# A change to a kernel

A Trainium2 kernel in raw Bass. Each change is traced through the code before it is run; then its result is given, and at the end why.

## The inputs

From the reference program:

~~~python
D_MODEL = 1024
BATCH = 1
SEQ = 256
DEPTH = 2
N_A_LAYERS = DEPTH // 2
N_B_LAYERS = DEPTH - N_A_LAYERS
CONV_WIDTH = 31
DIFF_HEADS = 8
DIFF_HEAD_DIM = 64
DIFF_V_DIM = 2 * DIFF_HEAD_DIM
ROT_DIM = DIFF_HEAD_DIM // 4
ROPE_THETA = 500000.0
Q_BLOCK = 128
MEM_TOKENS = 256
MEM_HEADS = 4
MEM_HEAD_DIM = D_MODEL // MEM_HEADS
FFN_HIDDEN = -(-(8 * D_MODEL) // (3 * 256)) * 256
RMS_EPS = 1e-6
LN_EPS = 1e-5
SUBLN_EPS = 1e-5
DEPTH_2 = 1
HEAD_DIM = 64
N_HEADS = D_MODEL // HEAD_DIM
NSA_HEADS = N_HEADS // 2
SWA_HEADS = N_HEADS - NSA_HEADS
NSA_KV = 2
NSA_GROUP = NSA_HEADS // NSA_KV
SWA_KV = 2
SWA_GROUP = SWA_HEADS // SWA_KV
MIX_WIDTH = (NSA_HEADS + SWA_HEADS) * HEAD_DIM
SWA_WINDOW = 128
NSA_WINDOW = 512
CMP_LEN = 32
CMP_STRIDE = 16
CMP_HIDDEN = 256
SLC_BLOCK = 64
SLC_TOPK = 16
NSA_BRANCHES = 3
BAND_QBLOCK = 128
SLC_QCHUNK = 64
D_FF = 2816
CONV_WIDTH_2 = 3
ROPE_THETA_2 = 10000.0
NEG = -1e30
BIG = 1e9
IN_WIDTH = int(sum(IN_SIZES))
def setup_inputs(seed=0):
    out = dict(first_inputs(seed))
    for name, value in second_inputs(seed + 1).items():
        if name != "x":
            out[name + "_2"] = value
    return out
def setup_inputs(seed=0):
    import zlib
    import numpy as np
    out = dict(_drawn_inputs(seed))
    spreads = {}
    factors = {'norm_mix': 3.047,
     'norm_mem': 8.0,
     'conv_b_pw1': 4.466,
     'conv_ln_b': 3.877,
     'kv_norm': 3.374,
     'diff_lambda_q1': 3.781,
     'diff_lambda_k1': 5.542,
     'diff_lambda_q2': 2.847,
     'diff_lambda_k2': 5.1,
     'diff_subln_g': 3.686,
     'swa_sinks_2': 4.062,
     'conv_b_2': 3.345}
    for name, (base, spread) in spreads.items():
        noise = np.random.default_rng([zlib.crc32(name.encode()), seed]).standard_normal(out[name].shape)
        drawn = base * np.exp(spread * noise) if base else spread * noise
        out[name] = __import__('jax').numpy.asarray(drawn.astype(out[name].dtype))
    for name, factor in factors.items():
        out[name] = (out[name] * factor).astype(out[name].dtype)
    return out
~~~

## The kernel

This version passes the check below. Parts that the changes do not touch are left out, as marked.

~~~python
import concourse.bass as bass
from concourse import mybir
from contextlib import ExitStack, contextmanager
import math
import numpy as np
F32 = mybir.dt.float32
F32R = mybir.dt.float32r
BF16 = mybir.dt.bfloat16
I32 = mybir.dt.int32
U32 = mybir.dt.uint32
ALU = mybir.AluOpType
ACT = mybir.ActivationFunctionType
AX_X = mybir.AxisListType.X
P = 128
D = 1024
S = 256
NT = S // P
DC = D // P
FF = 2816
FC = FF // P
KC = 8
MB = 256
# ... lines 23 to 38 left out
RMS_EPS, LN_EPS, SUBLN_EPS = 1e-6, 1e-5, 1e-5
# ... lines 40 to 42 left out
HALF = KC // 2
# ... lines 44 to 52 left out
T0, G0, L0 = {}, {}, {}
_t = _g = _l = 0
for _name, _nt, _ng in PLAN:
    T0[_name], G0[_name], L0[_name] = _t, _g, _l
# ... lines 57 to 82 left out
class Chain:
    def __init__(self, eng, sem):
        self.eng, self.sem, self.base, self.k, self.i, self.per = eng, sem, 0, 0, None, 0
    def link(self, ins):
        self.wait(self.mark(ins))
        return ins
# ... lines 89 to 93 left out
        at = self.base + k
        self.eng.wait_ge(self.sem, at if self.i is None else self.i * self.per + at)
    @contextmanager
    def loop(self, n, per, start=0):
        self.base += self.k
        self.k = 0
        if n - start == 1:
            yield start
            assert self.k == per, (self.k, per)
            self.base += per
        else:
            with self.eng.Fori(start, n) as i:
                self.i, self.per = i, per
                self.base -= start * per
                yield i
                assert self.k == per, (self.k, per)
                self.i = None
            self.base += n * per
        self.k = 0
@contextmanager
def loop(eng, n, start=0):
    if n - start == 1:
        yield start
    else:
        with eng.Fori(start, n) as i:
            yield i
class Steps:
    def __init__(self, sem, steps):
        self.sem, self.first, self.n = sem, {}, dict(steps)
        total = 0
# ... lines 124 to 126 left out
    def at(self, name, k=None):
        return self.first[name] + (self.n[name] if k is None else k)
def build(nc, weights, consts, x_in, mem_in, positions, out):
    ctx = ExitStack()
    with ctx:
        def sb(name, shape, dt=F32, where=ctx):
            return where.enter_context(nc.sbuf_tensor(name, shape, dt))
        def sem(name):
            return ctx.enter_context(nc.semaphore(name))
        raw = [sb(f"raw{j}", [P, KC, MB]) for j in range(2)]
        whi = [sb(f"whi{j}", [P, KC, MB], F32R) for j in range(2)]
        wlo = [sb(f"wlo{j}", [P, KC, MB], F32R) for j in range(2)]
        X = sb("X", [P, DC, S])
        SQ = sb("SQ", [P, DC, S])
        with ExitStack() as shared:
            Hhi, Hlo = sb("Hhi", [P, DC, S], F32R, shared), sb("Hlo", [P, DC, S], F32R, shared)
# ... lines 143 to 146 left out
        MEM = sb("MEM", [P, DC, S])
        EW = sb("EW", [P, 2, 2, 2 * S])
        FH = sb("FH", [P, FC, S], F32R)
        with ExitStack() as shared:
            KVr = sb("KVr", [P, 4 * DC, S], F32R, shared)
        MKV = sb("MKV", [P, 4 * DC, S])
# ... lines 153 to 160 left out
        rt = sb("rt", [P, 4, 16])
# ... lines 162 to 171 left out
        with ExitStack() as shared:
            FL = sb("FL", [P, FC, S], F32R, shared)
# ... lines 174 to 190 left out
        MG = MKV[:, 16:24, :]
        M2 = MKV[:, 0:8, :]
        gain_rows = {"g_post2": MEM[:, 4:8, :], "g_fpost2": MEM[:, 0:4, :]}
        sums_of = sb("sums_of", [P, 3, NT, 4])
        total = sb("total", [P, NT])
        SUMS = {"post2": 0, "fpre2": 1, "fpost2": 2}
        acc = [ctx.enter_context(nc.psum_tensor(f"acc{j}", [P, 2, S], F32)) for j in range(2)]
        sc = ctx.enter_context(nc.psum_tensor("sc", [P, 4, 2 * S], F32))
        tp = ctx.enter_context(nc.psum_tensor("tp", [P, 2 * S], F32))
        st = ctx.enter_context(nc.psum_tensor("st", [P, 2 * S], F32))
        tap_sums = sc[:, 0, 0:S], sc[:, 1, 0:S]
        turned_of = [PT, MEM[:, 0:4, :].rearrange("p (b a) s -> p b (a s)", b=2)]
        halves = lambda bank: bank.rearrange("p (a b) -> p a b", a=2)
        late_part = {2: halves(sc[:, 2, :]), 3: halves(sc[:, 3, :])}
        out_sums = [halves(sc[:, 0, :]), halves(sc[:, 1, :]), acc[0][:, :, :], acc[1][:, :, :]]
        out_weights = [(whi[0], wlo[0]), (whi[1], wlo[1]), (Hhi, Hlo),
# ... lines 207 to 213 stand in the diff
        head_loaded = [sem(f"head_loaded{p}") for p in range(3)]
        hi_head, lo_head = sem("hi_head"), sem("lo_head")
        ones_ready = sem("ones_ready")
        chunks_summed, ln_joined = sem("chunks_summed"), sem("ln_joined")
        part_done, part_taken, mix_out = sem("part_done"), sem("part_taken"), sem("mix_out")
        held_loaded = [sem(f"held_loaded{j}") for j in range(2)]
        hi_out, lo_dve = sem("hi_out"), sem("lo_dve")
        tile_done, acc_free = sem("tile_done"), sem("acc_free")
        s_given, s_taken, s_sq, s_h = sem("given"), sem("taken"), sem("sq_ready"), sem("h_ready")
        stat_ready, rt_ready, spread_ready, st_used = (sem(n) for n in ("stat_ready", "rt_ready", "spread_ready", "st_used"))
        gain_loaded, first_tap, late_free = sem("gain_loaded"), sem("first_tap"), sem("late_free")
        tokens_ready, hid_turned, hid_copied = sem("tokens_ready"), sem("hid_turned"), sem("hid_copied")
        s_done, nb_ready, exp_done, p_ready = sem("s_done"), sem("nb_ready"), sem("exp_done"), sem("p_ready")
        t_done, pt_ready, pv_done = sem("t_done"), sem("pt_ready"), sem("pv_done")
        rot_used, turned_zero = sem("rot_used"), sem("turned_zero")
        partner_in = [sem(f"partner_in{j}") for j in range(3)]
        consts_ready, conv_done, hid_ready, cmp_mm, cmp_ready = (sem(n) for n in ("consts_ready", "conv_done", "hid_ready", "cmp_mm", "cmp_ready"))
        x_final, out_done, u_ready = sem("x_final"), sem("out_done"), sem("u_ready")
        pairs_joined = sem("pairs_joined")
        rows_scaled = sem("rows_scaled")
        rows_loaded, x_turned, h_turned = sem("rows_loaded"), sem("x_turned"), sem("h_turned")
        prod_ready, prod_used, conv_share = sem("prod_ready"), sem("prod_used"), sem("conv_share")
        dve_chain, act_chain, pool_chain = sem("dve_chain"), sem("act_chain"), sem("pool_chain")
        given = Steps(s_given, [("lam", 1), ("ln_sq", 4), ("ln", 4), ("rope", 1), ("gu0", 11), ("sub", 4), ("gu1", 11),
                                ("z", 2), ("post", 4), ("up2", 22)])
        taken = Steps(s_taken, [("x0", 4), ("lam", 1), ("pw1", 4), ("ln", 4), ("pw2", 4), ("rope", 1),
                                ("attn_mem0", 4), ("memo0", 4), ("gu0", 22), ("down0", 4), ("sub", 4), ("diffo", 4),
# ... lines 241 to 247 stand in the diff
        NORMS = ["mix0", "ln_mu", "ln_var", "mem0", "ffn0", "attn1", "sub", "mem1", "ffn1", "final", "pre2", "out2"]
        N0 = {name: k for k, name in enumerate(NORMS)}
        RT = {"sub": 0, "out2": 1, "attn1": 2, "pre2": 3, "post2": 1, "fpre2": 0, "fpost2": 2}
        IN_COLUMNS = ["sub", "fpre2"]
        SQ_OF = {"mix0": "mix0", "ln_var": "ln", "mem0": "pw2", "ffn0": "memo0", "attn1": "down0", "mem1": "diffo", "ffn1": "memo1",
                 "final": "down1", "pre2": "down1"}
# ... lines 254 to 257 left out
        ROT_SLOT = {"diffk": 8, "diffq": 0, "win": 0}
        APART = {"diffk": 8, "diffq": 8, "win": 2}
        def rot_chunks(name, k):
            return 1 if T0[name] + k == SWA_KEYS else 2
        KC_SLOT, Q_SLOT, KS_SLOT, KW_SLOT, KSW_SLOT, VC_SLOT = 0, 2, 10, 11, 12, 14
# ... lines 263 to 298 left out
        def nsa_units():
            units = []
            for n, c in enumerate((4, 5, 6, 7)):
                for qt in range(NT):
                    nk = (qt + 1) * P
                    u = dict(kind="swa", scale=NSA_SCALE, keys=nk, group=n, slot=Q_SLOT + c, S=[], T=[], PV=[], qt=qt, c=c,
                             last=qt == NT - 1)
# ... lines 306 to 319 left out
            for n, c in enumerate((0, 1, 2, 3)):
                for qt in range(NT):
                    units.append(dict(kind="nsa", scale=NSA_SCALE, keys=(qt + 1) * P, group=4 + n, slot=Q_SLOT + c, qt=qt, c=c,
                                      last=qt == NT - 1))
            return units
        ATTN = {"attn_mem0": mem_units(0), "attn_diff": diff_units(), "attn_mem1": mem_units(1),
# ... lines 326 to 415 left out
        def _(pe):
            ident = C("ident")
            def three(dst, w, wl, x, xl, first, last):
                pe.matmul(dst, w, x, start=first, stop=False)
                pe.matmul(dst, w, xl, start=False, stop=False)
                return pe.matmul(dst, wl, x, start=False, stop=last)
            def tile_in(t):
                pe.wait_ge(lo_dve, t + 1)
# ... lines 424 to 452 left out
            def columns(j, xhi, xlo, m, ks=range(KC), turned=False, first=True, last=True, to=None, width=MB):
                o = slice(m * P, (m + 1) * P)
                for k in ks:
                    w, wl, x, xl = whi[j][:, k, :], wlo[j][:, k, :], xhi[:, k, :], xlo[:, k, :]
# ... lines 457 to 464 left out
            def stage(name, xhi, xlo, turned=False, source=None, norm_name=None, before_pair=None):
                start = 0
                to = first_acc if norm_name else None
                if source is not None:
# ... lines 469 to 473 left out
                    if h.n[source] == 4:
                        for p in range(4):
                            if before_pair:
                                before_pair(p)
                            pe.wait_ge(s_h, h.at(source, p + 1))
# ... lines 479 to 485 left out
                    else:
                        pe.wait_ge(s_h, h.at(source))
                        for m in range(2):
                            mm = columns(0, xhi, xlo, m, to=to)
                    mm.then_inc(tile_done, 1)
                    def stats(of, src=SQ):
                        if of in joined.first:
                            pe.wait_ge(pairs_joined, joined.at("pre2", 3) if of == "final" else joined.at(of))
                        else:
                            pe.wait_ge(s_sq, sq.at(SQ_OF[of]))
# ... lines 496 to 499 left out
                    pe.wait_ge(acc_free, G0[name] + 2)
                    columns(1, xhi, xlo, 0)
                    columns(1, xhi, xlo, 1).then_inc(tile_done, 1)
# ... lines 503 to 508 left out
                for begin, end in spans:
                  if begin == end:
                      continue
                  with loop(pe, end, begin) as i:
                    for j in range(2):
                        tile_in(2 * i + (L0[name] + j))
                        pe.wait_ge(acc_free, 2 * i + (G0[name] + j + (0 if norm_name and begin == 1 and j == 0 else 1)))
# ... lines 516 to 522 stand in the diff
                        j = (3 * g + part) % 2
                        ks = range(8 * part, min(8 * part + 8, FC))
                        tile_in(6 * i + (L0[name] + 3 * g + part))
                        for some in (ks[:4], ks[4:]):
                            if follow:
                                pe.wait_ge(s_h, h.at(source, some[-1] // 2 + 1))
# ... lines 529 to 540 stand in the diff
                group(0, 0, follow=True)
# ... lines 542 to 547 stand in the diff
                for k in range(chunks):
                    if ready:
                        ready(k)
                    mm = pe.matmul(st[:, 0:S], ones[:, :], src[:, k, :], start=k == 0, stop=k == chunks - 1)
                mm.then_inc(stat_ready, 1)
            def to_tokens(name):
                pe.wait_ge(st_used, N0[name] + 1)
                pe.wait_ge(acc_free, G0[{"attn1": "diffk", "pre2": "win"}[name]] + 3)
                for tt in range(NT):
                    mm = pe.matmul(st[:, tt:tt + 1], R[0:1, tt * P:(tt + 1) * P], ones[0:1, 0:1], start=True, stop=True)
                mm.then_inc(tokens_ready, 1)
            def group_stats(name, g):
                norm_name, columns_of = {"attn_diff": ("sub", lambda slot: slot), "attn_nsa": ("out2", lambda slot: slot // 4)}[name]
                slot = [u["slot"] for u in ATTN[name] if u["group"] == g][0] - (Q_SLOT if name == "attn_nsa" else 0)
                pe.wait_ge(s_sq, sq.at(name, g + 1))
                if g == 0:
                    pe.wait_ge(st_used, N0[norm_name])
# ... lines 565 to 577 left out
            def cmp_scores(n):
                banks = [sc[:, 2 * (n % 2) + m, 0:P].rearrange("p (c t k) -> p c t k", c=4, t=2) for m in range(2)]
# ... lines 580 to 613 left out
            def attention(name, steps={}, between={}, between_step=None):
                units, u0 = ATTN[name], U0[name]
                summed = 8 if "mem" in name else 0
# ... lines 617 to 703 left out
            for layer, before in ((0, "pw2"), (1, "diffo")):
                stage(f"memq{layer}", Hhi, Hlo, source=before, norm_name=f"mem{layer}")
                pe.wait_ge(acc_free, G0[f"attn_mem{layer}"] + 2)
                attention(f"attn_mem{layer}")
                stage(f"memo{layer}", Ohi, Olo, source=f"attn_mem{layer}")
                stage(f"gu{layer}", Hhi, Hlo, source=f"memo{layer}", norm_name=f"ffn{layer}")
                down(f"down{layer}", f"gu{layer}")
                if layer == 1:
                    break
# ... lines 713 to 719 stand in the diff
                                                13: (2, 0), 15: (2, 1), 17: (2, 2), 18: (2, 3)},
                          between_step=late_keys)
                for part in range(4):
                    late_keys(3, part)
                pe.wait_ge(late_free, 4)
                spread("sub", [(2 * hd + tt, sc[:, hd // 2, (hd % 2) * S + tt * P:][:, 0:P])
# ... lines 726 to 729 left out
            pe.wait_ge(acc_free, G0["win"] + 7)
            columns(0, Hhi, Hlo, 0).then_inc(tile_done, 1)
            tile_in(L0["win"] + 7)
            pe.wait_ge(acc_free, G0["win"] + 8)
            for m in range(2):
                mm = columns(1, Hhi, Hlo, m)
            mm.then_inc(tile_done, 1)
            to_tokens("pre2")
            tile_in(L0["winv"])
            pe.wait_ge(acc_free, G0["winv"] + 1)
            for m in range(2):
                mm = columns(0, Hhi, Hlo, m, turned=True, width=WIDTHS[SWA_VALUES])
            mm.then_inc(tile_done, 1)
            def hidden_part(n):
                kv, j = n // 2, (T0["cmp"] + n) % 2
                if n % 2 == 0:
                    pe.wait_ge(s_h, h.at("z", kv + 1))
                    if kv:
                        pe.wait_ge(mix_out, 1)
                    else:
                        pe.wait_ge(acc_free, G0["win"] + 8 + 2)
# ... lines 751 to 755 left out
                mm.then_inc(tile_done, 1)
# ... lines 757 to 787 left out
                tile_in(L0["wout"] + t)
# ... lines 789 to 807 left out
            def nsa_part(t):
                if t < 2:
                    pe.wait_ge(exp_done, LAST_UNIT + 1)
                elif t == 2:
                    pe.wait_ge(acc_free, G0["wout"] + 2)
                else:
                    pe.wait_ge(pt_ready, LAST_UNIT + 1)
                if t == 0:
                    pe.wait_ge(s_h, h.at("outn"))
                heads_part(t, (0, 1, 2, 3), out_sums[t]).then_inc(tile_done, 1)
            attention("attn_nsa", {5: turn_hidden, 7: compressed, 8: lambda: pe.wait_ge(cmp_ready, 1),
# ... lines 819 to 822 left out
            def turn_x(p):
                if p < 2:
                    pe.wait_ge(acc_free, G0["wout"] + p + 3)
# ... lines 826 to 831 left out
            def turn_sum(p):
                pe.wait_ge(s_given, given.at("post", p + 1))
# ... lines 834 to 843 left out
            pe.wait_ge(pt_ready, LAST_UNIT + 1)
            for t in range(1, 4):
                nsa_part(t)
            for p in range(4):
                turn_x(p)
# ... lines 849 to 855 stand in the diff
            def split(load, j, done=None, between=None, width=MB):
                act.wait_ge(raw_loaded[j], load)
                if done is not None:
                    act.wait_ge(tile_done, done)
                act.activation(whi[j][:, 0:HALF, 0:width], raw[j][:, 0:HALF, 0:width], ACT.Copy).then_inc(hi_out, 1)
                if between:
                    between()
                act.activation(whi[j][:, HALF:KC, 0:width], raw[j][:, HALF:KC, 0:width], ACT.Copy).then_inc(hi_out, 1)
            def out_weight_half(t, half):
                tt = T0["wout"] + t
                k = slice(half * HALF, (half + 1) * HALF)
                if not half:
                    act.wait_ge(raw_loaded[t % 2], 16 * (tt // 2 + 1))
                    act.wait_ge(tile_done, T0["wins"] + 1)
                act.activation(out_weights[t][0][:, k, :], raw[t % 2][:, k, :], ACT.Copy).then_inc(hi_out, 1)
            def ahead(name, i, per, k, last=False, between=None):
                t = T0[name] + k
                if not last and not (isinstance(i, int) and per * i + t + 2 in WHOLE_TILES):
                    split(16 * (per // 2) * i + 16 * (t // 2 + 2), (T0[name] + k) % 2, per * i + (t + 1), between,
                          WIDTHS.get(t + 2, MB) if isinstance(i, int) and i == 0 else MB)
            def acc_out(name, g):
                act.wait_ge(acc_free, g + (G0[name] + 3))
# ... lines 878 to 881 left out
            def gcol(name):
                return lambda c: cst[:, bass.ds(c + C0[name][0], 1)] if not isinstance(c, int) else C(name, c, 1)
            def pair(t, c):
                return t[:, bass.ds(c, 2), :] if not isinstance(c, int) else t[:, c:c + 2, :]
            def square_sums(name, k, srcs):
                if k == 0 and name != "post2":
                    act.wait_ge(s_sq, sq.at({"fpre2": "wout", "fpost2": "post"}[name]))
# ... lines 889 to 911 stand in the diff
                        for g in range(2):
                            def weights(ks):
                                for kk in ks:
                                    ahead(name, i, per, kk)
                            ks = range(g * per // 2, (g + 1) * per // 2)
                            def parts():
# ... lines 918 to 928 left out
                                act.activation(pair(SQ, c), pair(src, c), ACT.Square).then_inc(s_sq, 1)
# ... lines 930 to 935 left out
            def plain(name):
                turns = NTILES[name] // 2
                for i in range(turns):
                    for j in range(2):
                        if name == "win" and 2 * i + j == 7:
                            window_blocks(0)
                        rotated = 2 * i + j < ROTS.get(name, 0)
                        if rotated:
                            as_it_is(name, 2 * i + j)
                        ahead(name, i, 2, j)
                        if rotated:
                            partners(name, 2 * i + j)
            def as_it_is(name, k):
                at, n = ROT_SLOT[name] + 2 * k, rot_chunks(name, k)
                act.wait_ge(tile_done, T0[name] + k + 1)
                src = first_acc if k == 0 and name != "diffq" else acc[k % 2][:, :, :]
                act.activation(A[:, at:at + n, :], src[:, 0:n, :], ACT.Copy).then_inc(acc_free, 1)
            def partners(name, k):
                n, at, every, chunks = ROT0[name] + k, ROT_SLOT[name] + 2 * k, APART[name], rot_chunks(name, k)
# ... lines 955 to 999 left out
            def attention(name, steps={}):
# ... lines 1001 to 1021 left out
                for s in range(len(units) + 5):
                    if s in steps:
                        steps[s]()
                    if s < len(units):
# ... lines 1026 to 1033 left out
                        for m in range(2):
                            if u["kind"] == "cmp":
                                break
                            if u["kind"] == "nsa":
                                for b in range(2):
                                    k = slice(b * u["keys"], (b + 1) * u["keys"])
                                    ins = act.activation(EW[:, n % 2, m, k], sc[:, 2 * (n % 2) + m, k], ACT.Exp,
                                                         bias=nb[:, n % 2, 2 * m + b:2 * m + b + 1], scale=u["scale"],
                                                         accum_out=rs[:, n % 2, 2 * m + b:2 * m + b + 1])
                                continue
                            ins = act.activation(E[:, n % 3, m, 0:u["keys"]], sc[:, 2 * (n % 2) + m, 0:u["keys"]], ACT.Exp,
                                                 bias=nb[:, n % 2, m:m + 1], scale=u["scale"],
                                                 accum_out=rs[:, n % 2, m:m + 1])
# ... lines 1047 to 1051 left out
                    if s >= 5 and units[s - 5]["last"]:
# ... lines 1053 to 1056 left out
                        else:
                            slot = units[s - 5]["slot"]
# ... lines 1059 to 1164 left out
            def gain_row(name):
                at = GAIN_ROWS[name]
                act.dma_start(gain_rows[name], consts[:, at:at + D].rearrange("p (a b) -> p a b", a=4)).then_inc(rows_loaded, 16)
# ... lines 1168 to 1236 left out
        def _(dve):
# ... lines 1238 to 1257 left out
            def ahead(name, i, per, k, last=False, between=None):
                t = T0[name] + k + 2
                if not last and not (isinstance(i, int) and per * i + t in WHOLE_TILES):
                    lower((T0[name] + k) % 2, 2 * per * i + 2 * (split_before(t) + 1), between,
                          width=WIDTHS.get(t, MB) if isinstance(i, int) and i == 0 else MB)
            def tile(name, i, per, k):
                dve.wait_ge(tile_done, per * i + (T0[name] + k + 1))
# ... lines 1265 to 1270 left out
            def out_acc(ins):
                ins.then_inc(acc_free, 1)
# ... lines 1273 to 1277 left out
            def inverse_root(name, n, div, eps, dst, times=None, between=None, sums=None):
                if sums is None:
                    dve.wait_ge(stat_ready, N0[name] + 1)
                v, y, a = (nw[:, q, 0:n] for q in range(3))
                if sums is not None:
                    if times is None:
                        link(dve.tensor_scalar(v, sums, 1.0 / div, eps, op0=ALU.mult, op1=ALU.add))
                    else:
                        link(dve.scalar_tensor_tensor(out=v, in0=sums, scalar=1.0 / div, in1=times, op0=ALU.mult, op1=ALU.mult))
                        link(dve.tensor_scalar(v, v, eps, None, op0=ALU.add))
                elif times is None:
                    dve.tensor_scalar(v, st[:, 0:n], 1.0 / div, eps, op0=ALU.mult, op1=ALU.add).then_inc(st_used, 1)
                    dve.wait_ge(st_used, N0[name] + 1)
                else:
                    dve.scalar_tensor_tensor(out=v, in0=st[:, 0:n], scalar=1.0 / div, in1=times, op0=ALU.mult, op1=ALU.mult)\
                        .then_inc(st_used, 1)
                    dve.wait_ge(st_used, N0[name] + 1)
                    link(dve.tensor_scalar(v, v, eps, None, op0=ALU.add))
                link(dve.tensor_scalar(y.bitcast(I32), v.bitcast(I32), -0.5, float(0x5F1FFFF9), op0=ALU.mult, op1=ALU.add))
                link(dve.scalar_tensor_tensor(out=a, in0=y, scalar=-GUESS_SLOPE, in1=v, op0=ALU.mult, op1=ALU.mult))
                link(dve.tensor_tensor(out=a, in0=a, in1=y, op=ALU.mult))
                link(dve.scalar_tensor_tensor(out=y, in0=a, scalar=GUESS_TOP, in1=y, op0=ALU.add, op1=ALU.mult))
                if between:
                    between()
                link(dve.scalar_tensor_tensor(out=a, in0=y, scalar=CUBIC_SCALE, in1=v, op0=ALU.mult, op1=ALU.mult))
                link(dve.tensor_tensor(out=a, in0=a, in1=y, op=ALU.mult))
                link(dve.scalar_tensor_tensor(out=a, in0=a, scalar=-1.25 / CUBIC_SCALE, in1=a, op0=ALU.add, op1=ALU.mult))
                return dve.scalar_tensor_tensor(out=dst, in0=a, scalar=1.875, in1=y, op0=ALU.add, op1=ALU.mult)
            NORM_LINKS = 1 + 3 + 4
            SUM_LINKS = 2 + NORM_LINKS
            def sum_columns(name, before, dst, times=None):
                dve.wait_ge(s_sq, sq.at(before))
                link(dve.reduce_sum(total[:, :], sums_of[:, SUMS[name], :, :], axis=AX_X))
                return inverse_root(name, NT, D, RMS_EPS, dst, times=times, sums=total[:, :])
            def gain_row(name, t):
                return gain_rows[name][:, t, :].unsqueeze(1).broadcast_to((P, NT, MB))
            def norm(name, between=None, eps=RMS_EPS):
                if name != "pre2":
                    link(inverse_root(name, S, D, eps, R[:, :]))
                    return
                link(inverse_root("final", S, D, eps, RF))
                between[0]()
                link(dve.tensor_tensor(out=R[:, :], in0=RF, in1=RF, op=ALU.mult))
                link(inverse_root("pre2", S, D, eps, R[:, :], times=R[:, :], between=between[1]))
# ... lines 1322 to 1348 stand in the diff
                        for g in range(2):
                            def weights(ks):
                                for kk in ks:
                                    ahead(name, i, per, kk)
                            ks = range(g * per // 2, (g + 1) * per // 2)
# ... lines 1354 to 1356 left out
                            if name == "pw2":
                                dve.scalar_tensor_tensor(out=pair(X, c)[:, 0, :], in0=acc[g][:, 0, :], scalar=col("b_pw2", c),
                                                         in1=pair(X, c)[:, 0, :], op0=ALU.add, op1=ALU.add)
                                dve.scalar_tensor_tensor(out=pair(X, c)[:, 1, :], in0=acc[g][:, 1, :], scalar=col("b_pw2", c + 1),
                                                         in1=pair(X, c)[:, 1, :], op0=ALU.add, op1=ALU.add).then_inc(acc_free, 1)
                            else:
                                dve.tensor_tensor(out=pair(X, c), in0=acc[g][:, :, :], in1=pair(X, c), op=ALU.add)\
                                    .then_inc(acc_free, 1)
                            if not g:
                                weights(ks[-1:])
                            def parts():
                                if outs:
                                    dve.wait_ge(acc_free, 2 * i + (G0[name] + g + 3))
# ... lines 1370 to 1372 left out
                                if outs:
                                    ins.then_inc(s_h, 1)
                                if g and name in JOINED_BEHIND:
                                    dve.wait_ge(s_sq, 2 * i + sq.at(name, 2))
# ... lines 1377 to 1411 left out
            def rotate(name, k):
                n, at, chunks = ROT0[name] + k, ROT_SLOT[name] + 2 * k, rot_chunks(name, k)
# ... lines 1414 to 1523 left out
            def attention(name, steps={}):
# ... lines 1525 to 1533 left out
                            out_acc(dve.tensor_copy(A[:, units[s - 4]["slot"], :], a[:, 0, :]))
                def out_rest(s):
                    if name == "attn_nsa" and 6 <= s and units[s - 6]["last"]:
                        g, slot = units[s - 6]["group"], units[s - 6]["slot"]
# ... lines 1538 to 1717 left out
            dve.sem_inc(st_used, 1)
            for p in range(1, 4):
                dve.wait_ge(s_sq, sq.at("ln", p + 1))
                if p > 1:
                    dve.wait_ge(ln_joined, p - 1)
                dve.tensor_tensor(out=SQ[:, 0:2, :], in0=SQ[:, 0:2, :], in1=SQ[:, 2 * p:2 * p + 2, :], op=ALU.add).then_inc(ln_joined, 1)
# ... lines 1724 to 1727 left out
            def ln_rest(p):
                dve.wait_ge(s_taken, taken.at("ln", p + 1))
                dve.tensor_tensor(out=Olo[:, 2 * p:2 * p + 2, :], in0=SQ[:, 2 * p:2 * p + 2, :],
                                  in1=f(Ohi[:, 2 * p:2 * p + 2, :]), op=ALU.subtract).then_inc(s_h, 1)
# ... lines 1732 to 1743 left out
                                              op0=ALU.mult, op1=ALU.add))
            link(dve.tensor_scalar(r0, r0, -PI_IN, PI_IN, op0=ALU.max, op1=ALU.min))
            link(dve.scalar_tensor_tensor(out=r1, in0=r0, scalar=-1.0, in1=r0, op0=ALU.mult, op1=ALU.max))
            dve.tensor_scalar(r1, r1, -1.0, math.pi / 2, op0=ALU.mult, op1=ALU.add).then_inc(s_given, 1)
            dve.wait_ge(acc_free, G0["pw2"] + 2)
            residual("pw2", 2, [(Hhi, Hlo, "g_mem0")])
# ... lines 1750 to 1767 stand in the diff
                attention(f"attn_mem{layer}")
                residual(f"memo{layer}", 2, [(Hhi, Hlo, f"g_ffn{layer}")])
                ffn(f"gu{layer}", f"ffn{layer}")
                if layer == 1:
                    break
                residual("down0", 6, [(Hhi, Hlo, "g_kv"), (H2hi, H2lo, "g_mix1")])
# ... lines 1774 to 1776 left out
                ahead("diffk", 0, 4, 1)
                rotate("diffk", 0)
                rotate("diffk", 1)
                projected("diffk", 2)
                projected("diffk", 3)
# ... lines 1782 to 1788 stand in the diff
                dve.wait_ge(spread_ready, IN_COLUMNS.index("sub") + 1)
                dve.wait_ge(acc_free, G0["attn_diff"] + 8 + 2)
                for p in range(4):
                    q = A[:, 2 * p:2 * p + 2, :]
                    dve.tensor_tensor(out=q, in0=sc[:, p, :].rearrange("p (a b) -> p a b", a=2), in1=q, op=ALU.mult).then_inc(s_given, 1)
                for p in range(4):
                    dve.wait_ge(s_taken, taken.at("sub", p + 1))
                    q = slice(2 * p, 2 * p + 2)
                    dve.scalar_tensor_tensor(out=Olo[:, q, :], in0=A[:, q, :], scalar=gsub[:, 0:1], in1=f(Ohi[:, q, :]),
                                             op0=ALU.mult, op1=ALU.subtract).then_inc(s_h, 1)
# ... lines 1799 to 1811 left out
            def window_blocks(kv):
                if kv:
                    dve.wait_ge(s_h, h.at("z", kv))
                    dve.wait_ge(acc_free, G0["win"] + 8 + 2)
# ... lines 1816 to 1895 left out
            def lower_half(j, half, n):
                k = slice(half * HALF, (half + 1) * HALF)
                dve.wait_ge(hi_out, 2 * (split_before(T0["up2"]) + n) + half + 1)
# ... lines 1899 to 1901 left out
            for t in range(4):
                tile("wout", 0, 4, t)
                dve.wait_ge(part_taken, 2 * t + 2 if t < 2 else t + 3)
                for tt in range(NT):
                    part = M2[:, 4 * tt + t, :]
                    ins = dve.scalar_tensor_tensor(out=part, in0=out_sums[t][:, tt, :], scalar=quotient[:, tt:tt + 1],
                                                   in1=part, op0=ALU.mult, op1=ALU.add)
                ins.then_inc(acc_free, 1)
                dve.wait_ge(acc_free, G0["wout"] + t + 3)
# ... lines 1911 to 1925 left out
            def lows(p):
                dve.wait_ge(s_taken, taken.at("post", p + 1))
                lo_scaled(pair(Hlo, 2 * p), halves(sc[:, p, :]), pair(Hhi, 2 * p), "g_fpre2", 2 * p).then_inc(s_h, 1)
            add_rows(0)
            for p in range(3):
                add_rows(p + 1)
                lows(p)
            lows(3)
            lower_half(1, 1, 1)
            dve.memset(TG[:, :, 0:2], 0.0)
# ... lines 1936 to 1948 stand in the diff
TURNED2 = [d + 32 * half for d in range(32) for half in range(2)]
def in_heads(order, a, n=MB):
    return [c + d for c in range(a, a + n, HD2) for d in order]
def column_tile(w, cols, k0=0):
    part = w[k0:k0 + KC * P][:, cols]
    tile = np.zeros((KC * P, MB), w.dtype)
    tile[:part.shape[0], :part.shape[1]] = part
    return tile.reshape(KC, P, MB).transpose(1, 0, 2).reshape(P, KC * MB)
def weight_tiles(w):
    rng = lambda a, n=MB: list(range(a, a + n))
    tiles = []
# ... lines 1960 to 1965 stand in the diff
            tiles.append(column_tile(m, rng(width + c)))
    def deep(m):
        for c in range(0, D, MB):
            for k in range(0, FF, KC * P):
                tiles.append(column_tile(m, rng(c), k))
# ... lines 1971 to 1975 left out
    for layer in range(2):
        plain(w["mem_w_q"][layer])
        plain(w["mem_w_o"][layer])
        for c in range(0, FF, MB):
            tiles.append(column_tile(w["ffn_w_gate"][layer], rng(c)))
            tiles.append(column_tile(w["ffn_w_up"][layer], rng(c)))
        deep(w["ffn_w_down"][layer])
# ... lines 1983 to 1989 stand in the diff
    at = np.cumsum([0, 512, 128, 128, 128, 128, 128, 128, 24, 512, 128, 128])
    q_n, k_c, v_c, k_s, v_s, k_w, v_w, g_n, q_w, k_sw, v_sw = (int(a) for a in at[:-1])
    pairs = [hd for c in range(4) for hd in (c, 4 + c)]
    turned = lambda a, n=P: in_heads(TURNED2, a, n)
    tiles.append(column_tile(win, turned(k_c, 64) * 2 + turned(k_c + 64, 64) * 2))
# ... lines 1995 to 2002 left out
    for kv in range(2):
        for k in range(0, CMP_LEN * HD2, KC * P):
            w1 = w["cmp_w1_2"][0, kv]
            tiles.append(column_tile(w1 if kv else w1[in_heads(TURNED2, 0, CMP_LEN * HD2)], rng(0), k))
    tiles.append(column_tile(win, rng(v_s, P) + rng(v_w, P)))
# ... lines 2008 to 2014 stand in the diff
    def vec(v):
        return v.reshape(-1, P).T
    def every(v):
        return np.broadcast_to(v.reshape(1, -1), (P, v.size))
    def in_turn(v, width):
# ... lines 2020 to 2051 left out
    for tt in range(NT):
# ... lines 2053 to 2061 left out
    return np.concatenate([parts[name] for name, _ in CONSTS] + rows_of, 1)
def kernel(**inputs):
# ... lines 2064 to 2066 left out
    tiles, rows = weight_tiles(w)
# ... lines 2068 to 2073 left out
    args = [nc.dram_tensor(n, a.shape, mybir.dt.from_np(a.dtype), kind="ExternalInput").ap() for n, a in arrays.items()]
    args.append(nc.dram_tensor("out", (S, D), F32, kind="ExternalOutput").ap())
# ... lines 2076 to 2078 left out
~~~

## The check

Each version is built for the chip and then run in the instruction-level simulator with its race detector on. The run must end, and the outputs must be finite and agree with the reference within bounds. A version can fail by a data race, a semaphore race, a deadlock, NaN or inf, wrong values, a read of memory that it has not written, or a refusal by the build. The simulator fills memory that was never written with NaN and refuses most reads of bytes that still belong to an earlier tile. The race detector takes semaphore waits and drains, with what follows from them, as order. Queue order serves between TensorE's matmuls and transposes, except in the row-tile case below; on another engine it does not order a compute instruction's write after an earlier compute instruction's read, whatever the distance. It also counts as data races, when nothing orders them, two engines on one PSUM bank and 32-partition quadrant, reads included; two matmuls from different row tiles of one tiling mode into one bank and quadrant; and two Pool instructions in which different Q7 cores both read or both write the same 16 partitions, the cores being counted from each operand's start partition. A wait on an engine's compute instruction covers its earlier compute instructions. Most reads of SBUF or PSUM bytes last written under another tensor's name are refused, padding included.

## Change 1, to the kernel above

~~~diff
--- before.py
+++ after.py
@@ -207,7 +207,6 @@
                        (KVr[:, 8:16, :], KVr[:, 24:32, :])]
         first_acc = tp[:, :].rearrange("p (a b) -> p a b", a=2)
         second_tp = acc[1][:, :, :].rearrange("p a b -> p (a b)")
-        last_rows = [acc[1][:, 0, :], sc[:, 0, 0:S]]
         raw_loaded = [sem(f"raw_loaded{j}") for j in range(2)]
         cst_loaded, mem_loaded, pos_loaded = (sem(n) for n in ("cst_loaded", "mem_loaded", "pos_loaded"))
         x_loaded = [sem(f"x_loaded{p}") for p in range(4)]
@@ -241,7 +240,7 @@
                                 ("attn_mem1", 4), ("memo1", 4), ("gu1", 22), ("down1", 4), ("z0", 1), ("gates", 1), ("z1", 1),
                                 ("outn", 8), ("post", 4), ("up2", 22)])
         sq = Steps(s_sq, [("mix0", 4), ("ln", 4), ("pw2", 4), ("memo0", 4), ("down0", 4), ("attn_diff", 8), ("diffo", 4),
-                          ("memo1", 4), ("down1", 4), ("attn_nsa", 8), ("wout", 4), ("post", 4), ("down2", 5)])
+                          ("memo1", 4), ("down1", 4), ("attn_nsa", 8), ("wout", 4), ("post", 4), ("down2", 4)])
         h = Steps(s_h, [("x0", 4), ("ln", 4), ("pw2", 4), ("attn_mem0", 4), ("memo0", 4), ("gu0", 11),
                         ("down0", 4), ("sub", 4), ("diffo", 4), ("attn_mem1", 4), ("memo1", 4), ("gu1", 11), ("down1", 4),
                         ("z", 2), ("outn", 8), ("post", 4), ("up2", 11)])
@@ -516,7 +515,7 @@
                         for m in range(2):
                             mm = columns(j, xhi, xlo, m, turned=turned)
                         mm.then_inc(tile_done, 1)
-            def down(name, source, turned=False):
+            def down(name, source):
                 def group(i, g, follow=False):
                     pe.wait_ge(acc_free, 2 * i + (G0[name] + g + 1))
                     for part in range(3):
@@ -529,12 +528,6 @@
                             for m in range(2):
                                 for k in some:
                                     o = slice(m * P, (m + 1) * P)
-                                    if turned:
-                                        dst = last_rows[m] if i == g == 1 else acc[g][:, m, :]
-                                        mm = three(dst, FH[:, k, o], FL[:, k, o], whi[j][:, k - 8 * part, :],
-                                                   wlo[j][:, k - 8 * part, :],
-                                                   k == 0 and (m == 0 or i == g == 1), k == FC - 1 and (m == 1 or i == g == 1))
-                                        continue
                                     mm = three(acc[g][:, m, :], whi[j][:, k - 8 * part, o], wlo[j][:, k - 8 * part, o],
                                                FH[:, k, :], FL[:, k, :], m == k == 0, m == 1 and k == FC - 1)
                         mm.then_inc(tile_done, 1)
@@ -542,6 +535,38 @@
                 group(0, 1)
                 for g in range(2):
                     group(1, g)
+            def broad_tile(j, banks, xhi, xlo, chunks, k0, end, tts=range(NT)):
+                for tt in tts:
+                    o = slice(tt * P, (tt + 1) * P)
+                    for k, c in enumerate(chunks):
+                        w, wl = (t[j][:, 2 * (k + k0):2 * (k + k0) + 2, :] for t in (whi, wlo))
+                        mm = three(banks[tt], xhi[:, c, o], xlo[:, c, o], w, wl, c == 0, c == end - 1)
+                return mm
+            def shared_values():
+                for o in range(2):
+                    for part in range(2):
+                        t = 2 * o + part
+                        tile_in(L0["diffv"] + t)
+                        if t == 0:
+                            pe.wait_ge(acc_free, G0["diffv"] + 2)
+                        banks = [acc[tt][:, :, :] for tt in range(NT)] if o == 0 else [halves(sc[:, tt, :]) for tt in range(NT)]
+                        broad_tile(part, banks, Hhi, Hlo, range(HALF * part, HALF * part + HALF), 0, DC).then_inc(tile_done, 1)
+            def broad_down():
+                for o in range(2):
+                    banks = [halves(sc[:, 2 * o + tt, :]) for tt in range(NT)]
+                    for q in range(6):
+                        tile_in(L0["down2"] + 6 * o + q)
+                        chunks = range(HALF * q, min(HALF * q + HALF, FC))
+                        if o == 0:
+                            pe.wait_ge(s_h, h.at("up2", chunks[-1] // 2 + 1))
+                        if o == 1 and q >= 4:
+                            continue
+                        broad_tile(q % 2, banks, FH, FL, chunks, 0, FC).then_inc(tile_done, 1)
+                for tt in range(NT):
+                    for q in (4, 5):
+                        chunks = range(HALF * q, min(HALF * q + HALF, FC))
+                        mm = broad_tile(q % 2, banks, FH, FL, chunks, 0, FC, (tt,))
+                    mm.then_inc(tile_done, 1)
             def norm_stats(name, src=SQ, ready=None, chunks=DC):
                 if N0[name] > 0:
                     pe.wait_ge(st_used, N0[name])
@@ -713,7 +738,7 @@
                 stage("diffk", Hhi, Hlo, source="down0", norm_name="attn1")
                 stage("diffq", H2hi, H2lo)
                 to_tokens("attn1")
-                stage("diffv", Hhi, Hlo, turned=True)
+                shared_values()
                 pe.wait_ge(acc_free, G0["attn_diff"] + 2)
                 pe.wait_ge(rot_used, ROT0["win"])
                 attention("attn_diff", between={0: (0, 0), 1: (0, 1), 2: (0, 2), 3: (0, 3), 5: (1, 0), 7: (1, 1), 9: (1, 2), 11: (1, 3),
@@ -849,7 +874,7 @@
             pe.wait_ge(acc_free, G0["wout"] + 2 + 3)
             meanwhile(14, acc[0][:, 0, 0:P])
             stage("up2", Hhi, Hlo, source="post", norm_name="fpre2", before_pair=sums_turned)
-            down("down2", "up2", turned=True)
+            broad_down()
         @block.scalar
         def _(act):
             ac = Chain(act, act_chain)
@@ -889,23 +914,19 @@
                 for tt, src in enumerate(srcs):
                     ins = act.activation(SQ[:, 2 * k + tt, :], src, ACT.Square, accum_out=sums_of[:, SUMS[name], tt, k:k + 1])
                 ins.then_inc(s_sq, 1)
+            def last_squares(o, tt):
+                act.activation(halves(SQ[:, 4 * o + 2 * tt:4 * o + 2 * tt + 2, :].rearrange("p a b -> p (a b)")), halves(sc[:, 2 * o + tt, :]),
+                               ACT.Square, accum_out=sums_of[:, SUMS["fpost2"], tt, o:o + 1]).then_inc(s_sq, 1)
             def last_down():
-                for t in range(4):
-                    i, ks = t // 2, range(3 * (t % 2), 3 * (t % 2) + 3)
-                    for kk in ks[:-1] if t % 2 else ks:
-                        ahead("down2", i, 6, kk, last=i == 1 and kk >= 4)
-                    if t < 3:
-                        act.wait_ge(rows_scaled, t + 1)
-                        square_sums("fpost2", t, [acc[t % 2][:, tt, :] for tt in range(NT)])
-                        if t % 2:
-                            ahead("down2", i, 6, ks[-1])
-                        continue
-                    act.wait_ge(tile_done, T0["down2"] + 3 * t + 3)
-                    for tt, src in enumerate(last_rows):
-                        if tt:
-                            act.wait_ge(rows_scaled, 4)
-                        act.activation(SQ[:, 2 * t + tt, :], src, ACT.Square,
-                                       accum_out=sums_of[:, SUMS["fpost2"], tt, t:t + 1]).then_inc(s_sq, 1)
+                for t in range(10):
+                    ahead("down2", t // 6, 6, t % 6)
+                    if t == 5:
+                        act.wait_ge(s_sq, sq.at("post"))
+                        for tt in range(NT):
+                            last_squares(0, tt)
+                for tt in range(NT):
+                    act.wait_ge(tile_done, T0["down2"] + 11 + tt)
+                    last_squares(1, tt)
             def residual(name, per, outs):
                 for start, stop in [(0, 2)]:
                     with loop(act, stop, start) as i:
@@ -1322,27 +1343,27 @@
                 link(dve.tensor_tensor(out=R[:, :], in0=R[:, :], in1=RF, op=ALU.mult))
             def norm_columns(name, n, div, eps):
                 inverse_root(name, n, div, eps, rt[:, RT[name], 0:n]).then_inc(rt_ready, 1)
+            def gained(o, tt):
+                return dve.tensor_tensor(out=M2[:, 4 * tt + 2 * o:4 * tt + 2 * o + 2, :], in0=halves(sc[:, 2 * o + tt, :]),
+                                         in1=gain_rows["g_fpost2"][:, 2 * o:2 * o + 2, :], op=ALU.mult)
             def last_down():
-                dve.wait_ge(rows_loaded, 2 * 16)
-                for t in range(4):
-                    i, ks = t // 2, range(3 * (t % 2), 3 * (t % 2) + 3)
-                    for kk in ks[:-1]:
-                        ahead("down2", i, 6, kk, last=i == 1 and kk >= 4)
-                    tile("down2", i, 6, ks[-1])
-                    if t == 3:
-                        for tt in (1, 0):
-                            if tt == 0:
-                                dve.wait_ge(s_sq, sq.at("down2", 4))
-                            dve.tensor_tensor(out=M2[:, 4 * tt + t, :], in0=last_rows[tt], in1=gain_rows["g_fpost2"][:, t, :],
-                                              op=ALU.mult).then_inc(rows_scaled, 1)
-                        continue
-                    dve.tensor_tensor(out=M2[:, t::4, :], in0=acc[t % 2][:, :, :], in1=gain_row("g_fpost2", t), op=ALU.mult)                        .then_inc(rows_scaled, 1)
-                    if t != 1:
-                        ahead("down2", i, 6, ks[-1])
-                    dve.wait_ge(s_sq, sq.at("down2", t + 1))
-                    dve.sem_inc(acc_free, 1)
-                    if t == 1:
-                        ahead("down2", i, 6, ks[-1])
+                for t in range(10):
+                    ahead("down2", t // 6, 6, t % 6)
+                    if t == 5:
+                        dve.wait_ge(rows_loaded, 2 * 16)
+                        for tt in range(NT):
+                            gained(0, tt)
+                for tt in range(NT):
+                    tile("down2", 0, 12, 10 + tt)
+                    gained(1, tt)
+                    dve.wait_ge(s_sq, sq.at("down2", 3 + tt))
+                    final, summed = rt[:, RT["fpost2"], tt:tt + 1], total[:, tt:tt + 1]
+                    link(dve.reduce_sum(summed, sums_of[:, SUMS["fpost2"], tt:tt + 1, 0:2], axis=AX_X))
+                    link(inverse_root("fpost2", 1, D, RMS_EPS, final, sums=summed))
+                    for half in range(2):
+                        c = slice(4 * tt + 2 * half, 4 * tt + 2 * half + 2)
+                        dve.scalar_tensor_tensor(out=M2[:, c, :], in0=M2[:, c, :], scalar=final, in1=MG[:, c, :],
+                                                 op0=ALU.mult, op1=ALU.add).then_inc(x_final, 1)
             def residual(name, per, outs):
                 for start, stop in [(0, 2)]:
                     with loop(dve, stop, start) as i:
@@ -1750,18 +1771,19 @@
             def to_tokens(name):
                 dve.wait_ge(tokens_ready, RT[name] - 1)
                 link(dve.tensor_copy(rt[:, RT[name], 0:NT], st[:, 0:NT]))
-            def values(name, dst, norm_name):
-                to_tokens(norm_name)
-                for start, stop in ((0, 1), (1, 2)):
-                    with loop(dve, stop, start) as i:
-                        for j in range(2):
-                            tile(name, i, 2, j)
-                            for tt in range(NT):
-                                ins = dve.tensor_scalar(dst(i, j, tt), acc[j][:, tt, :], rt[:, RT[norm_name], tt:tt + 1], None, op0=ALU.mult)
-                            out_acc(ins)
-                            ahead(name, i, 2, j)
-            def slot(t, c):
-                return t[:, bass.ds(c, 1), :].rearrange("p o s -> p (o s)") if not isinstance(c, int) else t[:, c, :]
+            def shared_values():
+                to_tokens("attn1")
+                ahead("diffv", 0, 4, 0)
+                for o in range(2):
+                    tile("diffv", 0, 4, 2 * o + 1)
+                    for tt in range(NT):
+                        src = acc[tt][:, :, :] if o == 0 else halves(sc[:, tt, :])
+                        ins = dve.tensor_scalar(MKV[:, 2 * DC + 4 * o + tt:2 * DC + 4 * o + tt + 3:2, :], src,
+                                                rt[:, RT["attn1"], tt:tt + 1], None, op0=ALU.mult)
+                        ins.then_inc(acc_free, 2)
+                    ahead("diffv", 0, 4, 2 * o + 1)
+                    if o == 0:
+                        ahead("diffv", 0, 4, 2)
             for layer in range(2):
                 project(f"memq{layer}", A, f"mem{layer}")
                 dve.wait_ge(acc_free, G0[f"attn_mem{layer}"] + 2)
@@ -1782,7 +1804,7 @@
                 for k in range(4):
                     projected("diffq", k)
                 dve.wait_ge(acc_free, G0["diffv"] + 2)
-                values("diffv", lambda i, j, tt: slot(MKV, 4 * i + (2 * DC + 2 * j + tt)), "attn1")
+                shared_values()
                 attention("attn_diff")
                 norm_columns("sub", 16, P, SUBLN_EPS)
                 ahead("memk1", 0, 4, 2)
@@ -1936,13 +1958,6 @@
             link(dve.memset(TU[:, :, 0:2], 0.0))
             conv_ffn("up2", "fpre2")
             last_down()
-            final = rt[:, RT["fpost2"], 0:NT]
-            link(sum_columns("fpost2", "down2", final))
-            for tt in range(NT):
-                for half in range(2):
-                    c = slice(4 * tt + 2 * half, 4 * tt + 2 * half + 2)
-                    dve.scalar_tensor_tensor(out=M2[:, c, :], in0=M2[:, c, :], scalar=final[:, tt:tt + 1], in1=MG[:, c, :],
-                                             op0=ALU.mult, op1=ALU.add).then_inc(x_final, 1)
 TURNED1 = [d + 8 * half for d in range(8) for half in range(2)]
 _rest = iter(range(ROT1, HD2))
 TURNED1 = [TURNED1[p // 8 * 2 + p % 8] if p % 8 < 2 else next(_rest) for p in range(HD2)]
@@ -1960,6 +1975,13 @@
     def plain(m, order=range(HD2)):
         for c in range(0, m.shape[1], MB):
             tiles.append(column_tile(m, in_heads(order, c)))
+    def broad(m):
+        for c in range(0, D, 2 * MB):
+            for k in range(0, m.shape[0], HALF * P):
+                part = m[k:k + HALF * P, c:c + 2 * MB]
+                tile = np.zeros((HALF * P, 2 * MB), m.dtype)
+                tile[:part.shape[0]] = part
+                tiles.append(tile.reshape(HALF, P, 2 * MB).transpose(1, 0, 2).reshape(P, KC * MB))
     def halves(m, width):
         for c in range(0, width, MB):
             tiles.append(column_tile(m, rng(c)))
@@ -1983,7 +2005,7 @@
         if layer == 0:
             plain(w["w_k_shared"], TURNED1)
             plain(w["diff_w_q"][0], TURNED1)
-            plain(w["w_v_shared"])
+            broad(w["w_v_shared"])
             plain(w["mem_w_k"][1])
             plain(w["diff_w_o"][0])
     win = w["w_in_2"][0]
@@ -2008,7 +2030,7 @@
     rows = [64 * hd + d for hd in pairs for d in range(64)]
     plain(w["w_out_2"][0][rows + [512 + r for r in rows]])
     halves(w["w_up_2"][0], FF)
-    deep(w["w_down_2"][0])
+    broad(w["w_down_2"][0])
     assert len(tiles) == TILES
     return np.stack(tiles), rows
 def packed_constants(w, rows):
~~~

### Trace

1. Hunks in order.
 - `last_rows` goes.
 - `sq` "down2" drops from 5 to 4.
 - `down` loses its `turned` form.
 - PE gains `broad_tile`, `shared_values` (acc[0], acc[1], sc banks 0 and 1) and `broad_down` (sc banks 0 to 3).
 - PE's "diffv" stage becomes `shared_values()`, and "down2" becomes `broad_down()`.
 - ACT `last_down` reads sc through `last_squares` and writes SQ and `sums_of`, with no `rows_scaled`.
 - DVE `last_down` reads sc through `gained`, then finishes the norm per token tile.
 - DVE `values` becomes `shared_values`, counting `acc_free` by 2.
 - The closing norm at the end goes.
 - Host side: `broad` tiles for `w_v_shared` and `w_down_2`.

2. Tile counts. For `w_v_shared`, `broad` gives 2 column blocks times 1024/512 = 2 parts, so 4 tiles, as `plain` gave (1024/256). For `w_down_2` it gives 2 times ceil(2816/512) = 6, so 12, as `deep` gave (4 times 3). Each tile is [4 chunks, P, 512] laid out as P by 2048, so chunk k occupies raw rows 2k and 2k+1 of 256. `broad_tile` reads `2 * (k + k0):2 * (k + k0) + 2`, which matches. The zero tail in part 5 (22 - 20 = 2 chunks) is never multiplied. This closes.

3. Matmul shape. The stationary operand is `xhi[:, c, o]`, 128 by 128. The moving operand is 2 by 256 = 512 columns and the output is 512 fp32, one 2 KiB bank. `start` falls at c == 0 only and `stop` at c == end - 1, one group per bank. Operands are legal.

4. PE `shared_values`. For t=0 it waits `acc_free, G0["diffv"] + 2`, so everything earlier is released. Output o=0 goes to acc[0] and acc[1], and o=1 to sc banks 0 and 1. `tile_done` rises once per tile, four in all, as before.

5. DVE `shared_values`. How far does `acc_free` rise? The line `ins.then_inc(acc_free, 2)` stands at the same indentation as `ins = dve.tensor_scalar(`, inside `for tt in range(NT)`. So o=0, tt=0 gives +2 and tt=1 gives +2; o=1 gives another 4. The total is 8. The removed `values` called `out_acc(ins)` once per (i, j), with `ins.then_inc(acc_free, 1)`, a total of 4. PLAN, which sets G0, is left out but is not changed by the diff, so "diffv" still counts as 4 groups.

6. Consequence. Waits of the form G0[...] + 2 mean "all earlier groups released": DVE itself waits `G0["diffv"] + 2` after its four diffq tiles. After "diffv", PE waits `G0["attn_diff"] + 2`. If "attn_diff" follows "diffv" directly in PLAN, that is `G0["diffv"] + 6`, which the o=0 trip alone reaches (2 + 4). PE has by then issued its own o=1 tiles into sc banks 0 and 1 and goes on to `attention("attn_diff")`. ACT's exponent reads scores from `sc[:, 2 * (n % 2) + m, ...]`, so unit 0's scores land in sc banks 0 and 1. DVE's o=1 trip is still to read `halves(sc[:, tt, :])` there.

7. Does another wait hold PE? `pe.wait_ge(rot_used, ROT0["win"])` concerns rotation, which does not depend on DVE's o=1 trip as far as the printed lines show. The inside of PE's `attention` is left out, so a further wait there cannot be read. On the printed lines, PE's score write and DVE's read of sc bank 0 are unordered. The surplus of 4 also stays: later waits such as `G0["win"] + 7` are met four increments early, which exposes acc as well.

8. `broad_down`. For o=0 it writes sc banks 0 and 1 after `h.at("up2", 2)` for q=0 (chunks 0 to 3), then 4, 6, 8, 10, 11. The last sc readers before it are the "post" lows, each ending in s_h, which "up2" waits for. `tap_sums` also names sc 0 and 1, but its users are left out and nothing is concluded from it. For o=1, q=4 and 5 call `tile_in` and `continue`; the last loop then emits tt=0 over q=4,5 and tt=1 over q=4,5. `tile_done` gets 6 + 4 + 2 = 12, as before.

9. Last split tiles. ACT's loop runs t = 0..9, and `ahead` at t prepares tile t+2, so tiles 2 to 11 are covered. At t=5 `ahead` waits `tile_done` T0+6, so o=0 is complete before `last_squares(0, tt)`. On DVE, `lower` follows the matching `hi_out` (its body is left out).

10. Are ACT and DVE apart on sc? The old code ordered them: DVE incremented `rows_scaled` after its multiply and ACT waited `rows_scaled, t + 1` before squaring. For t == 3 it used different banks in opposite orders, with s_sq between. All of those waits and increments are gone. Now ACT waits `tile_done, T0["down2"] + 11 + tt` and reads `sc[:, 2 + tt, :]`. DVE runs `tile("down2", 0, 12, 10 + tt)`, which waits `T0 + 10 + tt + 1`, the same value, and `gained(1, tt)` reads the same bank. DVE's `dve.wait_ge(s_sq, sq.at("down2", 3 + tt))` comes after `gained`, so it does not order that read.

11. With tt=0, both engines wake on the same `tile_done` and read sc bank 2 over all 128 partitions. The Trainium skill's PSUM page states that ScalarE and VectorE reads of one bank and quadrant collide, reads against reads included. The o=0 pair, after t=5 on each engine, has no `rows_scaled` order either.

12. Remaining places. s_sq gets 2 + 2 = 4, agreeing with `sq`; DVE's waits of 3 and 4 fit. The reduction over `sums_of[..., 0:2]` has both columns written. `x_final` still gets 4 increments, two per tt. M2's gained halves are DVE writes read later by DVE after `link` calls, whose waits cover earlier instructions.

13. Weighing. Two independent faults appear: `acc_free` over-counted at "diffv", letting scores overwrite sc under DVE's read, and the unordered ACT and DVE reads of one sc bank in "down2". The second is plain from printed lines on every schedule; the first is met earlier if nothing hidden holds PE. Both are accesses to PSUM that nothing orders, so the forecast is a data race, ahead of any wrong value that would follow.

Verdict before the run: it fails with a data race (chance of passing: 4 in 100).

### Result

The version failed with a data race.

~~~text
PsumBankConflict: PSUM bank conflict (core 0): DVE READ(sc) and the earlier PE WRITE(sc) both use PSUM bank 2, partitions 0-31, and nothing orders them: the earlier instruction is PE instruction #3306 and engine DVE is only synchronized with PE instructions through #3303.
Prior Instruction I-2815 :  PE Matmult out=[dt.float32@sc_set:[[2048, 128], [1, 128]]] in=[dt.bfloat16@causal_b_set:[[128, 128], [1, 128]], dt.bfloat16@ident_b_set:[[128, 128], [1, 128]]] start_tensor_calc=False stop_tensor_calc=True tile_size=(128, 128) tile_position=(0, 0) 
Current Instruction I-9890 : DVE TensorScalarPtr out=[dt.float32@MKV_set+5120:[[8192, 128], [512, 2], [1, 256]]] in=[dt.float32@sc_set:[[2048, 128], [1, 512]], dt.float32@rt_set+32:[[64, 128], [1, 1]]] op0=AluOpType.mult reverse0=False op1=AluOpType.bypass reverse1=False apply_transpose=False is_tensor_scalar_addr=False is_scalar_tensor_tensor=False is_tensor_tensor_scan=False negate_second_output=False  update:S[acc_free]+=2
~~~

## Trying a fix

Steps 5 and 6 found it: I-9890, writing `MKV_set+5120` (slot 20, so o=1, tt=0), is the late read; I-2815 is the score-mask write admitted early; PSUM bank 2 is sc bank 0. One increment of 2 per o suffices. Steps 10 and 11's unordered reads need `rows_scaled` again.

~~~diff
--- before.py
+++ after.py
@@ -924,7 +924,9 @@
                         act.wait_ge(s_sq, sq.at("post"))
                         for tt in range(NT):
+                            act.wait_ge(rows_scaled, tt + 1)
                             last_squares(0, tt)
                 for tt in range(NT):
                     act.wait_ge(tile_done, T0["down2"] + 11 + tt)
+                    act.wait_ge(rows_scaled, 3 + tt)
                     last_squares(1, tt)
             def residual(name, per, outs):
@@ -1353,8 +1355,8 @@
                         dve.wait_ge(rows_loaded, 2 * 16)
                         for tt in range(NT):
-                            gained(0, tt)
+                            gained(0, tt).then_inc(rows_scaled, 1)
                 for tt in range(NT):
                     tile("down2", 0, 12, 10 + tt)
-                    gained(1, tt)
+                    gained(1, tt).then_inc(rows_scaled, 1)
                     dve.wait_ge(s_sq, sq.at("down2", 3 + tt))
                     final, summed = rt[:, RT["fpost2"], tt:tt + 1], total[:, tt:tt + 1]
@@ -1781,5 +1783,5 @@
                         ins = dve.tensor_scalar(MKV[:, 2 * DC + 4 * o + tt:2 * DC + 4 * o + tt + 3:2, :], src,
                                                 rt[:, RT["attn1"], tt:tt + 1], None, op0=ALU.mult)
-                        ins.then_inc(acc_free, 2)
+                    ins.then_inc(acc_free, 2)
                     ahead("diffv", 0, 4, 2 * o + 1)
                     if o == 0:
~~~

"diffv" now adds 4 to `acc_free`, and `G0["attn_diff"] + 2` is reached only by the last o=1 read. In "down2" each square waits for the multiply on its bank, with counts 1 to 4. DVE waits for squares only after its own increment, so no cycle arises. The remaining risk is left-out code: users of `tap_sums` during "up2", or other increments of `rows_scaled`. Chance of passing: 85 in 100.

The patched version passed the check.

The pass confirms that the check finds no conflict left in either place; the patched version was not run on a chip. The patch cures the fault: `acc_free` rises by 4, and every `last_squares` follows the `gained` on its bank. It gives up the overlap of those reads, which share a bank. The `rows_scaled` edits were not tested alone. That only the last o=1 read reaches `G0["attn_diff"] + 2` rests on the left-out PLAN.

## Why change 1 failed

The deciding rule comes from the message and the Trainium skill's PSUM page: two engines on one bank and quadrant need an order, reads against reads included. It covers both places. Before the change, `out_acc(ins)` once per group and the waits on `rows_scaled` and `s_sq` gave that order. A run on a chip could go wrong too: the page reports a collision error for a TensorE write that overlaps a VectorE read in time, with mostly wrong data read.

The trace in hindsight. Steps 5 and 6 decided it.

Step 6 rested on the unprinted PLAN and step 7 on the unprinted PE attention; the message settles that no further wait held PE's mask matmul back until DVE's o=1 read. Step 8's `tap_sums` users stay unseen, though the passing run reported no conflict there.

The second fault, ACT and DVE reading one sc bank in down2 (steps 10 and 11), was never reported, because the check stopped earlier. The patched version does not have it: ACT waits on `rows_scaled` for `tt + 1` and `3 + tt` before each `last_squares`. By the PSUM page's rule, that unordered read pair is a real hazard. Step 13 held that the other fault is met earlier if nothing hidden holds PE, and the run met that one first.

To carry over. When a rewritten loop regroups PSUM tiles, add up what every trip gives the shared release semaphore and compare it with the old total and the next stage's wait. Look at the indentation of the increment, because a doubled count inside the inner loop can release banks that are still to be read.
